# A change to a kernel

A Trainium2 kernel in raw Bass. Each change is traced through the code before it is run; then its result is given, and at the end why.

## The inputs

From the reference program:

~~~python
D_MODEL = 1024
BATCH = 1
SEQ = 256
DEPTH = 1
HEAD_DIM = 64
MOBA_HEADS = 8
DSA_HEADS = 8
N_HEADS = MOBA_HEADS + DSA_HEADS
MIX_WIDTH = N_HEADS * HEAD_DIM
MOBA_WIDTH = MOBA_HEADS * HEAD_DIM
DSA_WIDTH = DSA_HEADS * HEAD_DIM
MOBA_BLOCK = 256
MOBA_TOPK = 3
IDX_HEADS = 4
IDX_DIM = 64
DSA_TOPK_MAX = 256
N_BUCKETS = 32
MAX_DISTANCE = 4096
PEER_HEADS = 8
PEER_NKEYS = 128
PEER_EXPERTS = PEER_NKEYS * PEER_NKEYS
PEER_DKEY = 256
PEER_TOPK = 16
Q_CHUNK = 128
T_CHUNK = 128
EPS = 1e-6
PROJ_SIZES = (MOBA_WIDTH, MOBA_WIDTH, MOBA_WIDTH, DSA_WIDTH, DSA_WIDTH, DSA_WIDTH,
              IDX_HEADS * IDX_DIM, IDX_DIM, IDX_HEADS)
PROJ_WIDTH = 3 * MOBA_WIDTH + 3 * DSA_WIDTH + IDX_HEADS * IDX_DIM + IDX_DIM + IDX_HEADS
DEPTH_2 = 2
N_MIXERS = 2
ROPE_THETA = 10000.0
NORM_EPS = 1e-6
Q_BLOCK = 128
NSA_Q_HEADS = D_MODEL // HEAD_DIM
NSA_KV_HEADS = 4
NSA_GROUP = NSA_Q_HEADS // NSA_KV_HEADS
CMP_BLOCK = 32
CMP_STRIDE = 16
CMP_HIDDEN = 4 * HEAD_DIM
SEL_BLOCK = 64
def setup_inputs(seed=0):
    out = dict(first_inputs(seed))
    for name, value in second_inputs(seed + 1).items():
        if name != "x":
            out[name + "_2"] = value
    return out
def setup_inputs(seed=0):
    import zlib
    import numpy as np
    out = dict(_drawn_inputs(seed))
    spreads = {}
    factors = {'norm_attn': 7.068,
     'norm_ffn': 6.368,
     'norm_final': 7.559,
     'nsa_phi_b1_2': 44.17,
     'nsa_phi_b2_2': 41.144,
     'swa_sinks_2': 12.721,
     'ada_b_2': 3.611,
     'norm_g_2': 2.931,
     'nsa_cmp_pe_2': 4.271}
    for name, (base, spread) in spreads.items():
        noise = np.random.default_rng([zlib.crc32(name.encode()), seed]).standard_normal(out[name].shape)
        drawn = base * np.exp(spread * noise) if base else spread * noise
        out[name] = __import__('jax').numpy.asarray(drawn.astype(out[name].dtype))
    for name, factor in factors.items():
        out[name] = (out[name] * factor).astype(out[name].dtype)
    return out
~~~

## The kernel

This version passes the check below. Parts that the changes do not touch are left out, as marked.

~~~python
from contextlib import ExitStack
import numpy as np
import concourse.bass as bass
from concourse import mybir
F32 = mybir.dt.float32
F32R = mybir.dt.float32r
BF16 = mybir.dt.bfloat16
I32 = mybir.dt.int32
U32 = mybir.dt.uint32
ALU = mybir.AluOpType
ACT = mybir.ActivationFunctionType
AX = mybir.AxisListType.X
P = 128
D = 1024
DB = D // P
T = 256
# ... lines 17 to 30 left out
STREAM = [
# ... lines 32 to 35 left out
    ("nsa", 16),
# ... lines 37 to 52 left out
BY_DVE = [FIRST_CHUNK[name] + i for name, first, n in [("qk1", 0, 2), ("wq", 0, 2), ("v", HIGHS, NKEYS + 2), ("mlp2", 0, 2), ("mlp2", HIGHS, 64 + 2),
                                                    ("mlp3", 0, 2), ("mlp3", HIGHS, 64)] for i in range(first, n)]
# ... lines 55 to 58 left out
ADA_VECS = 18
# ... lines 60 to 66 left out
def shape_constants():
# ... lines 68 to 92 left out
    first = [16, 23, 32, 46, 64, 91, 128, 182]
    for m in range(ROW_COLS):
        d = T - 1 - m
        if d >= 0:
            rows[d if d < 16 else 15 + sum(d >= f for f in first), m] = 1
# ... lines 98 to 100 left out
A_XN = 0
A_QK = 2048
A_V = 6656
A_Y = 8704
A_BIAS = 10752
A_P = 14848
# ... lines 107 to 115 left out
A_ACC = 24576
# ... lines 117 to 120 left out
ADA_START = [A_P, A_P + D, A_PT, A_PT + D, A_Y, A_Y + D]
STARTS = len(ADA_START)
ADA_MIXER1, ADA_OUT1 = [A_Y, A_Y + D], [A_XN, A_XN + D]
A_QP = 2048
A_S = 28672
A_CAND = 26624
A_EQ = 24576
A_VALS = 24064
A_IDXF = 23808
A_SMALL = 22528
SMALL_BLOCK = A_SMALL // T
# ... lines 132 to 149 stand in the diff
A_WG = 26624
A_W2 = 27008
A_W2D = 27264
A_PE = 27520
A_B1R = 23808
A_HIDT = 24320
A_B2K = 27556
A_B2V = 27560
A_SINK = 27624
A_NF = 27648
A_HIDDEN = 8192
A_HIDDEN_LOW = 9216
# ... lines 162 to 171 stand in the diff
    with ctx:
        def sb(name, shape, dt=F32):
            return ctx.enter_context(nc.sbuf_tensor(name, shape, dt))
        class Sem(dict):
            def __missing__(self, name):
                self[name] = ctx.enter_context(nc.semaphore(name))
                return self[name]
        S = Sem()
        place, size = {}, 0
        for name, n in [("arena", NKEYS * T), ("ring", SLOTS * D), ("high", HIGHS * D), ("ht", DB * T), ("hth", DB * T)]:
# ... lines 182 to 185 left out
        def at(name, where, shape, dt=F32, offset=0):
            return nc.alloc_sbuf_tensor_at(name, shape, dt, offset=base + place[where] + offset)
        arena = at("arena", "arena", [P, NKEYS * T])
        HIDH = at("hidden_high", "arena", [P, HIDS, T], F32R, 4 * A_HIDDEN)
        HIDL = at("hidden_low", "arena", [P, HIDS, T], F32R, 4 * A_HIDDEN_LOW)
        narrow = at("narrow_parts", "arena", [P, 2, DB, 68], F32R, 4 * A_NARROW)
        ring = at("ring", "ring", [P, SLOTS, D])
        WL = at("weights_low", "ring", [P, SLOTS, D], F32R)
        WH = at("weights_high", "high", [P, HIGHS, D], F32R)
        HT = at("ht", "ht", [P, DB, T])
        HTL = at("ht_low", "ht", [P, DB, T], F32R)
        HTH = at("ht_high", "hth", [P, DB, T], F32R)
        onehot = sb("onehot", [P, ONEHOTS, 2, 4, P])
        ada_acc = at("ada_acc", "ht", [P, D])
        ga_parts = at("ga_parts", "ht", [P, 2, 2, T], F32R, 4 * D)
        ga_more = at("ga_more", "arena", [P, 2, 2, T], F32R, 4 * A_P)
        ada_ring = at("ada_ring", "hth", [P, 2, D])
# ... lines 203 to 210 left out
        ada_b = sb("ada_b", [P, ADA_VECS, DB])
        norms = sb("norms", [P, 10, DB])
        mod = sb("mod", [P, ADA_VECS, DB])
        scl = sb("scl", [P, 6, DB])
        gate = sb("gate", [P, 4, DB])
# ... lines 216 to 225 left out
        banks = ctx.enter_context(nc.psum_tensor("banks", [P, 8, 512], F32))
        bias_rows = nc.dram_tensor("bias_rows", (16, ROW_COLS), F32, kind="Internal")
        ident = const[:, C_IDENT:C_IDENT + P]
        ones = const[:, C_ONES:C_ONES + 16]
        iota = const[:, C_IOTA:C_IOTA + P]
        iota16 = const[:, C_IOTA:C_IOTA + 16]
        def A(first, *shape):
            n = int(np.prod(shape))
            v = arena[:, first:first + n]
            if len(shape) == 2:
                return v.rearrange("p (a b) -> p a b", a=shape[0])
            if len(shape) == 3:
                return v.rearrange("p (a b c) -> p a b c", a=shape[0], b=shape[1])
            if len(shape) == 4:
                return v.rearrange("p (a b c d) -> p a b c d", a=shape[0], b=shape[1], c=shape[2])
            return v
# ... lines 242 to 246 left out
        XN = A(A_XN, TT, D)
        ZN = A(A_Y2, TT, D)
# ... lines 249 to 251 left out
        def gate_columns(n):
            if n == 1:
                return ada_ring[:, 0, :].rearrange("p (b t) -> p b t", b=DB)
            return A(A_SQ if n else A_Y, DB, P)
        def gate_rows(n):
            if n == 1:
                return ada_ring[:, 1, :]
            return A(A_Y2 + (n % 2) * D if n else A_Y + D, D)
        def y_banks(t):
            return banks[:, 2 * t:2 * t + 2, :].rearrange("p a b -> p (a b)")
        def y_wait(engine, n, t, hf):
            if t and hf:
                engine.wait_ge(S["chunk_used"], LAST_OF_Y[n] + 1)
            else:
                engine.wait_ge(S["y_part"], 3 * n + 2 * t + hf + 1)
        def y_part(t, hf):
            return banks[:, 2 * t + hf, :]
        cols = [slice(0, 512), slice(512, D)]
        def xt_bank(n, b):
# ... lines 271 to 278 stand in the diff
            return ga_parts[:, j % 2]
        def x_group(n, t, hf):
            if n in (1, 2):
                return 4 + 4 * t + 2 * (n - 1) + hf + 1
            return 4 * n + 2 * t + hf + 1
        def rms_count(n, t):
            return 2 * 2 + 2 * t + (n - 2) + 1 if n in (2, 3) else TT * n + t + 1
        SQUARED = {0: 0, 1: 2, 2: 6, 3: 6, 4: 10, 5: 14, 6: 18}
        HALVED = [1, 4, 5, 6]
        BIAS = A(A_BIAS, 16, T)
        PR = A(A_P, 2, 4, T)
# ... lines 290 to 295 left out
        ACC1 = A(A_ACC, 6, D)
# ... lines 297 to 300 left out
        Q2 = A(A_Q, DB, T)
        RAW = A(A_RAW, 3, T)
        KD = A(A_KD, 8, T)
        KC, VC = A(A_KC, 2, T), A(A_VC, 2, T)
        Z = A(A_Z, 2, 4, T)
        WIN = A(A_WIN, 2, 16, 60)
        VV = A(A_VV, TT, 512)
        HID = A(A_HID, 4, 60)
# ... lines 309 to 315 left out
        GATE = A(A_GATE, 2, 48)
# ... lines 317 to 322 left out
        def plan(kinds, unit0, step0, order=lambda s: 0):
            steps, unit = [], unit0
            for g in range(4):
                for t in range(TT):
                    ks = kinds(g)
                    for n, kind in enumerate(ks):
                        steps.append(dict(kind=kind, unit=unit, t=t, g=g, first=n == 0, last=n == len(ks) - 1))
# ... lines 330 to 333 left out
        att2 = plan(lambda g: ["sel", "win", "cmp"], 8, 8, lambda s: (s["g"], s["g"] == 0 and s["last"]))
# ... lines 335 to 338 left out
        OUTS = {}
        n_out = 0
        for name, n in [("qk1", 18), ("wq", 16), ("u", NKEYS), ("nsa", 16), ("up2", 32), ("swa", 9), ("up3", 32)]:
            OUTS[name] = n_out
            n_out += n
        ROPE2, ROPE3 = len(ROPES2), len(ROPES3)
        block = ctx.enter_context(nc.Block())
        @block.sync
        def _(sp):
# ... lines 348 to 412 left out
            ahead = chunk["nsa"]
# ... lines 414 to 458 left out
            for t in range(TT):
                for hf in range(2):
                    sp.wait_ge(S["x_ready"], x_group(6, t, hf))
# ... lines 462 to 464 left out
        def _(pool):
# ... lines 466 to 485 left out
            lows(chunk["nsa"] + 2, chunk["phi"])
# ... lines 487 to 494 left out
        def _(pe):
# ... lines 496 to 534 left out
            def norm_transpose(n, between=lambda: None):
                for t in range(TT):
                    if t:
                        between()
                    pe.wait_ge(S["xn_ready"], TT * n + t + 1)
                    for b in range(DB):
                        m = pe.transpose(xt(n, b)[:, tile[t]],
                                         (XN2 if n == 2 else XN)[:, t, b * P:(b + 1) * P], ident)
                        if t == TT - 1 and b % 2:
                            m.then_inc(S["xt_ready"], 1)
            def y_ready(units, k):
                pe.wait_ge(S["y_low_ready"], units + 2 * (k // 2) + 2)
# ... lines 547 to 549 left out
            def ada_columns(accs, call):
                n = len(accs)
                for b in range(DB):
                    for v, acc in enumerate(accs):
                        at = b * n + v
                        m = pe.matmul(banks[:, SUM_BANK[call], at:at + 1], acc[:, b * P:(b + 1) * P], ones[:, 0:1],
                                      start=True, stop=True)
                m.then_inc(S["ada_summed"], 1)
            def ada_row_half(accs, bank, hf):
                n = len(accs)
                for v, acc in enumerate(accs):
                    m = pe.matmul(banks[0:n, bank + hf, :], one_of[:, 5 - v:5 - v + n], acc[:, hf * 512:(hf + 1) * 512],
                                  start=v == 0, stop=v == n - 1)
                if hf:
                    m.then_inc(S["ada_rows_ready"], 1)
            def ada_rows(accs, call):
                if call:
                    pe.wait_ge(S["mod_ready"], call)
                for hf in range(2):
                    ada_row_half(accs, 4, hf)
            def ada_turned(n, call):
                pe.wait_ge(S["ada_rows_taken"], ROW_CALLS.index(call) + 1)
                for b in range(DB):
                    m = pe.transpose(banks[:, SUM_BANK[call], b * n:(b + 1) * n], A(ADA_ROWS[call], D)[0:n, b * P:(b + 1) * P], ident[0:n, 0:n])
                m.then_inc(S["ada_summed"], 1)
# ... lines 575 to 609 left out
            def scores(s, keys, queries):
# ... lines 611 to 619 left out
                for j in range(4):
                    h = 4 * g + j
                    hp = half[h % 2]
                    pe.matmul(outs[j], queries(s, h)[hp, tile[t]], keys(s, h)[hp, 0:w], start=j < 2, stop=False,
                              skip_group_check=True)
                for j in range(4):
                    o, last = outs[j], outs[j][:, w - P:w] if w >= P else None
                    if kind in ("moba", "dsa"):
                        m = pe.matmul(o, flip, BIAS[:, 4 * g + j, T - w:T], start=False, stop=kind == "moba",
                                      skip_group_check=True)
                    if kind == "dsa":
                        m = pe.matmul(o, ident_b[:], sel_b[:, t, 0:w], start=False, stop=True, skip_group_check=True)
                    if kind in ("sel", "win"):
                        m = pe.matmul(last, ident_b[:], mask_b[:, 0, P:T], start=False, stop=True, skip_group_check=True)
                    if kind == "swa":
                        m = pe.matmul(o, ident_b[:], mask_b[:, 1, T - w:T], start=False, stop=True, skip_group_check=True)
                    if kind == "cmp":
                        m = pe.matmul(o, ident_b[:], cmp_b[:, t, 0:w], start=False, stop=True, skip_group_check=True)
# ... lines 638 to 649 left out
            def values(s, vals):
                n, t, g, w, u = s["n"], s["t"], s["g"], width(s), s["unit"]
                pe.wait_ge(S["pt_taken"], n + 1)
                if s["first"] and u >= 2:
                    pe.wait_ge(S["y_low_ready"], u - 1)
                kts = -(-w // P)
                for jj in range(2):
                    for kt in range(kts):
                        ww = min(P, w - kt * P)
                        for j in (2 * jj, 2 * jj + 1):
                            m = pe.matmul(banks[half[j % 2], 6 + u % 2, (j // 2) * P:(j // 2 + 1) * P],
                                          vals(s, 4 * g + j, kt)[0:ww], PT[0:ww, n % 2, j, kt, :],
                                          start=s["first"] and j < 2 and kt == 0, stop=s["last"] and kt == kts - 1,
                                          skip_group_check=True)
                m.then_inc(S["values_done"], 1)
            def attention(steps, keys, queries, vals, beside={}):
                for s in steps[:2]:
                    scores(s, keys, queries)
                if -1 in beside:
                    beside[-1]()
                for i, s in enumerate(steps):
                    if i + 2 < len(steps):
                        scores(steps[i + 2], keys, queries)
                    if i:
                        values(steps[i - 1], vals)
                    probs_transpose(s)
                    if i in beside:
                        beside[i]()
                values(steps[-1], vals)
# ... lines 679 to 685 left out
            for k in range(DB):
                if k == 3:
                    bias_by_distance()
                    norm_transpose(0)
# ... lines 690 to 696 left out
            for b in range(DB):
                pe.matmul(banks[:, 5, 2 * b + 1:2 * b + 2], ACC1[:, 1, b * P:(b + 1) * P], ones[:, 0:1], start=True, stop=True)
            pe.wait_ge(S["row_taken"], 1)
            for b in range(DB):
                m = pe.transpose(banks[:, 5, 2 * b:2 * b + 1], A(ADA_ROWS[0], D)[0:1, b * P:(b + 1) * P], ident[0:1, 0:1])
            m.then_inc(S["ada_summed"], 1)
# ... lines 703 to 729 left out
            attention(att1, lambda s, h: QK[:, (4 if s["kind"] == "moba" else 8) + h // 2, :],
                      lambda s, h: QK[:, (0 if s["kind"] == "moba" else 4) + h // 2, :],
                      lambda s, h, kt: V1[:, kt, h * HD:(h + 1) * HD])
            ada_turned(1, 1)
            deep("out1", 8, D, ready=lambda k: y_ready(0, k), y=0, rows_after=[(0, 2)])
            def summed_1():
                pe.wait_ge(S["ada_used"], ADA_BEFORE["peer"])
                ada_columns([ACC1[:, v, :] for v in range(3, 5)], 2)
            pe.wait_ge(S["gate_rows_taken"], 1)
            norm_transpose(1, summed_1)
# ... lines 740 to 754 left out
            u0, o0 = chunk["u"], OUTS["u"]
            with pe.Fori(0, WOVEN // SLOTS) as r:
                for s in range(SLOTS):
                    out = out_bank(o0 + s, r * SLOTS)
                    chunk_blocks(u0 + s, out, h_rhs, more=r * SLOTS)
# ... lines 760 to 769 left out
            def woven(i, more=0):
                out = out_bank(o0 + WOVEN + i, more)
                chunk_blocks(u0 + WOVEN + i, out, h_rhs, more=more, middle=lambda: gates(2 * i, more * 2))
# ... lines 773 to 778 left out
            for j in range(WOVEN + GROUPS // 2, NKEYS):
                chunk_blocks(u0 + j, out_bank(o0 + j), h_rhs)
            v0 = chunk["v"]
            def expert(j, t, first, last, w):
                x = gated(j)
                for hf in range(2):
                    m = passes(y_part(t, hf), (x[:, 0, tile[t]], x[:, 1, tile[t]]), columns_of(w, hf * 512, 512), first, last,
                               skip_group_check=True)
# ... lines 787 to 789 left out
            def experts(j, first, more=0):
                w = arrived_split(v0 + j, more)
                pe.wait_ge(S["ga_low_ready"], more + (j + 1))
                for t in range(TT):
                    m = expert(j, t, first, False, w)
# ... lines 795 to 805 left out
            for j in range(NKEYS - SLOTS, NKEYS - LEAD):
                experts(j, False)
                if j == NKEYS - 8:
                    ada_turned(1, 3)
                if j == NKEYS - 5:
                    broadcast_gate(1)
            for t in range(TT):
                for j in range(NKEYS - LEAD, NKEYS):
                    w = arrived_split(v0 + j)
                    pe.wait_ge(S["ga_low_ready"], j + 1)
                    m = expert(j, t, False, j == NKEYS - 1, w)
                    if t:
                        m.then_inc(S["chunk_used"], 1)
            def rope(units, u0, raw0, more):
                for i, (raw, kind, par) in enumerate(units):
                    u = u0 + i
# ... lines 822 to 829 stand in the diff
                                  start=True, stop=True)
                        m = pe.matmul(banks[:, u % 4, T:2 * T], rotdups[:, par, :], x,
                                      start=True, stop=True)
# ... lines 833 to 845 stand in the diff
                for m in (n - 1,):
                    for i, u in by.get(m, []):
                        rope([u], u0 + i, OUTS[name], 0)
            def mlp(name, norm):
                c0, o0, h0 = chunk["mlp" + name], OUTS["up" + name], 32 * (int(name) - 2)
                def up(c, n, more=None, ready=None):
                    chunk_blocks(c, out_bank(n, more), h_rhs, more=0 if more is None else more * 2, ready=ready)
                def down_tile(w, j, t, first, last):
                    for hf in range(2):
                        m = passes(y_part(t, hf), (HIDH[:, j % HIDS, tile[t]], HIDL[:, j % HIDS, tile[t]]),
                                   columns_of(w, hf * 512, 512), first, last)
# ... lines 857 to 859 left out
                def down(c, j, first=False, more=0):
                    w = arrived_split(c, more * 2)
                    pe.wait_ge(S["hidden_ready"], more + (h0 + j + 1))
                    for t in range(TT):
                        m = down_tile(w, j, t, first, False)
                    m.then_inc(S["chunk_used"], 1)
                up(c0, o0, ready=lambda k: h_ready(norm, k))
                for j in range(4):
                    up(c0 + 1 + 2 * j, o0 + 1 + j)
                    down(c0 + 2 + 2 * j, j, first=j == 0)
                with pe.Fori(0, 6) as r:
                    for j in range(4, 8):
                        up(c0 + 1 + 2 * j, o0 + 1 + j, more=r * 4)
                        down(c0 + 2 + 2 * j, j, more=r * 4)
                for j in range(29, 32):
                    up(c0 + 28 + j, o0 + j)
                for t in range(TT):
                    for j in range(32 - LEAD, 32):
                        w = arrived_split(c0 + 32 + j)
                        pe.wait_ge(S["hidden_ready"], h0 + j + 1)
# ... lines 880 to 895 stand in the diff
                for k in range(DB):
                    m = passes(banks[:, 4, t * P:t * P + 48], h_tile(k, t), (WGH[:, k, :], WGL[:, k, :]),
                               k == 0, k == DB - 1)
            m.then_inc(S["gate_ready"], 1)
            pe.wait_ge(S["out_taken"], OUTS["nsa"] + 16)
            deep("nsa_v", 4, 512, per=2, bank=6)
            def phi_hidden():
                pe.wait_ge(S["windows_ready"], 4)
                pe.wait_ge(S["phi_loaded"], 16 * 7)
                pe.wait_ge(S["vv_taken"], 2)
                for q in range(4):
# ... lines 907 to 909 left out
                    for l in range(4):
                        for kv in range(2):
                            m = pe.matmul(banks[window_rows[kv], 7, 0:T], WIN[:, kv, 4 * q + l, :],
                                          ring[:, (c + kv) % SLOTS, l * T:(l + 1) * T], start=q == 0 and l == 0, stop=False,
                                          skip_group_check=True)
# ... lines 915 to 917 left out
                for kv in range(2):
                    m = pe.matmul(banks[window_rows[kv], 7, 0:T], ones_row[0:1, 0:60], A(A_B1R, 2, T)[0:1, kv, :],
                                  start=False, stop=True, skip_group_check=True)
                m.then_inc(S["phi_done"], 1)
            def phi_turned():
# ... lines 923 to 931 left out
            def phi_out():
# ... lines 933 to 935 left out
                for g in range(4):
# ... lines 937 to 940 left out
                    m = pe.matmul(o, ones[0:1, 0:N_CMP], A(A_B2V, HD)[0:1, :], start=False, stop=True)
                m.then_inc(S["cmp_ready"], 1)
            pe.wait_ge(S["rope_done"], ROPE2)
            pe.wait_ge(S["gate_taken"], 1)
            def keys2(s, h):
                g = s["g"]
                if s["kind"] == "cmp":
                    return A(A_KCC, 64)[:, g * N_CMP:(g + 1) * N_CMP]
                return KD[:, g + (4 if s["kind"] == "win" else 0), :]
            def vals2(s, h, kt):
                g = s["g"]
                if s["kind"] == "cmp":
# ... lines 953 to 959 stand in the diff
                ada_columns([A(A_ACC3[v], D) for v in vecs], call)
            pe.wait_ge(S["gate_rows_taken"], 4)
            norm_transpose(3, lambda: summed_3(ADA_BEFORE["mlp2"], (12, 13), 6))
            mlp("2", 3)
            norm_transpose(4, lambda: summed_3(ADA_BEFORE["mlp2"] + 4 * DB, (14, 17), 7))
            roped_product("swa", 9, ROPES3, ROPE2, 4)
            w = arrived_split(chunk["swa"] + 9)
            for t in range(TT):
                for k in range(DB):
                    m = passes(banks[:, 4, t * P:(t + 1) * P], h_tile(k, t), columns_of(w, k * P, P), k == 0, k == DB - 1)
# ... lines 970 to 972 left out
            attention(att3, lambda s, h: KD[:, h // 8, :], lambda s, h: Q2[:, h // 2, :],
# ... lines 974 to 976 left out
            norm_transpose(5, lambda: summed_3(ADA_BEFORE["mlp2"] + 4 * DB, (15, 16), 8))
            mlp("3", 5)
        @block.scalar
        def _(act):
            def square_sum(n, t):
                if n:
                    act.wait_ge(S["x_ready"], x_group(n - 1, t, 1))
# ... lines 984 to 991 left out
            def x_squares(n, t):
                junk = XN[:, t, :] if n == 1 else SQUARES
                part, at = 72 + 2 * (n % 2) + t, 2 * n + t
                for hf in range(2):
                    act.wait_ge(S["x_ready"], x_group([0, 3, 4, 5][HALVED.index(n)], t, hf))
                    to = at if hf else part
# ... lines 998 to 1001 left out
                act.activation(small[:, 16 + at:17 + at], small[:, at:at + 1], ACT.Sqrt,
                               scale=1.0 / D, bias=small[:, part + 4:part + 5]).then_inc(S["rms_ready"], 1)
            def y_squares(k, t):
                at = 2 * (k % 2) + t
                part, rest, bias, rms = (small[:, i + at:i + at + 1] for i in (48, 64, 68, 52))
# ... lines 1007 to 1015 left out
            def take_ada(n, call):
                act.wait_ge(S["ada_rows_ready"], ROW_CALLS.index(call) + 1)
                bank = SUM_BANK[call] - 1
                act.activation(A(ADA_ROWS[call], D)[0:n, :], banks[0:n, bank:bank + 2, :].rearrange("p a b -> p (a b)"), ACT.Copy)\
                    .then_inc(S["ada_rows_taken"], 1)
# ... lines 1021 to 1031 left out
            def scaled(n):
# ... lines 1033 to 1038 left out
                for b in range(6):
                    act.wait_ge(S["xt_ready"], DB // 2 * n + b // 2 + 1)
                    act.activation(HT[:, b, :], xt(n, b), ACT.Identity,
                                   scale=scl[:, n, b:b + 1], bias=mod[:, v, b:b + 1]).then_inc(S["ht_by_act"], 1)
# ... lines 1043 to 1078 left out
            def attention(steps, first=lambda i: None, beside=lambda i: None):
                exps(steps[0])
                for i, s in enumerate(steps):
                    first(i)
                    if i:
                        take_probs(steps[i - 1])
                    beside(i)
                    if i > 1 and steps[i - 2]["last"]:
                        take_values(steps[i - 2])
                    if i + 1 < len(steps):
                        exps(steps[i + 1])
                take_probs(steps[-1])
                for s in steps[-2:]:
                    if s["last"]:
                        take_values(s)
# ... lines 1094 to 1096 left out
            for dst, src in [(ada_b[:], a["ada_b"]), (norms[:], a["norms"]), (valid[:], a["const"][:, C_VALID:C_VALID + 4])]:
# ... lines 1098 to 1108 left out
            act.activation(A(ADA_ROWS[0], D)[0:1, :], banks[0:1, 6:8, :].rearrange("p a b -> p (a b)"), ACT.Copy)\
# ... lines 1110 to 1139 left out
            take_ada(1, 1)
            attention(att1)
# ... lines 1142 to 1171 left out
            def experts(first, last):
# ... lines 1173 to 1176 left out
                for j in range(first * SLOTS, (first + 1) * SLOTS):
                    take_gelu(c0 + j, o0 + j, GA[:, j, :], None)
                if last == first + 1:
                    return
                with act.Fori(first + 1, last) as r:
# ... lines 1182 to 1237 left out
            take_ada(1, 3)
# ... lines 1239 to 1243 left out
                    act.activation([SIN, COS][f], [SIN, COS][f], ACT.Sin).then_inc(S["tables_ready"], 1)
                if j == NKEYS - 6:
                    load_roots()
                if j == NKEYS - 5:
                    take_gate(1)
            used(chunk["v"] + NKEYS - 4)
            square_sum(2, 0)
            square_sum(3, 0)
            used(chunk["v"] + NKEYS - 3)
            used(chunk["v"] + NKEYS - 2)
# ... lines 1254 to 1260 stand in the diff
                last_unit[raw] = i
            for m in range(16):
                used(chunk["nsa"] + m)
                o = OUTS["nsa"] + m
                if m in (2, 3):
                    dst, scale = VC[:, m - 2, :], 1.0
                else:
                    dst, scale = RAW[:, m % 3, :], 0.125 if 4 <= m < 12 else 1.0
                    if m >= 3 and m - 3 in last_unit:
                        act.wait_ge(S["rope_done"], last_unit[m - 3] + 1)
                act.activation(dst, banks[:, 6 + o % 2, 0:T], ACT.Copy, scale=scale).then_inc(S["out_taken"], 1)
                if m == 5:
                    act.wait_ge(S["rope_done"], 2)
                    for kv, src in ((0, KC), (1, VC)):
                        if kv:
                            act.wait_ge(S["out_taken"], OUTS["nsa"] + 4)
# ... lines 1277 to 1292 left out
            def beside_att2(i):
                if i == 2:
                    act.wait_ge(S["cmp_ready"], 1)
                    act.activation(A(A_KCC, 60), banks[:, 7, 0:60], ACT.Identity, bias=A(A_B2K, 1)).then_inc(S["cmp_taken"], 1)
                    act.activation(A(A_VCC, T)[0:N_CMP, :], banks[0:N_CMP, 7, T:2 * T], ACT.Copy).then_inc(S["cmp_taken"], 1)
                if i >= len(att2) - HIGHS:
                    used(chunk["phi"] + 8 + i - len(att2))
            attention(att2, take_hidden, beside_att2)
# ... lines 1301 to 1319 left out
            def branch_end(k, first):
                y_squares(k, 0)
                used(first)
                x_squares(4 + k, 0)
                used(first + 1)
                y_squares(k, 1)
                used(first + 2)
                x_squares(4 + k, 1)
                scaled(3 + k)
                used(first + 3)
# ... lines 1330 to 1346 left out
            attention(att3)
            act.wait_ge(S["branch_gate_ready"], 4)
# ... lines 1349 to 1354 left out
        def _(dve):
# ... lines 1356 to 1360 left out
            def add_ada(k, w, acc, layer):
                x = csilu[:, layer, k:k + 1]
                if k:
                    m = dve.scalar_tensor_tensor(out=acc, in0=w, scalar=x, in1=acc, op0=ALU.mult, op1=ALU.add)
                else:
                    m = dve.tensor_scalar(acc, w, x, None, ALU.mult)
                m.then_inc(S["ada_used"], 1)
            def mod_columns(vs, call):
                n = len(vs)
                vecs = slice(vs[0], vs[-1] + 1, vs[1] - vs[0] if n > 1 else 1)
# ... lines 1371 to 1377 stand in the diff
                add_ada(i % DB, A(slots[i % 2], D), acc, layer)
            def branch_gate(n):
                layer, kind = divmod(n, 2)
                dve.scalar_tensor_tensor(out=gate[:, n - 2, :], in0=mod[:, 6 * layer + (G2 if kind else G1), :], scalar=1.0,
                                         in1=norms[:, branch_row(n) + 1, :], op0=ALU.add, op1=ALU.mult)\
                    .then_inc(S["branch_gate_ready"], 1)
            def branch_row(n):
                layer, kind = divmod(n, 2)
                return 2 + 4 * (layer - 1) + 2 * kind
            def scale_column(n, norm_row):
                layer, kind = divmod(n, 2)
                v = 6 * layer + (SC2 if kind else SC1)
                dve.scalar_tensor_tensor(out=scl[:, n, :], in0=mod[:, v, :], scalar=1.0, in1=norms[:, norm_row, :],
                                         op0=ALU.add, op1=ALU.mult).then_inc(S["scl_ready"], 1)
# ... lines 1392 to 1394 left out
            def norm(k, t):
# ... lines 1396 to 1399 left out
            def x_bias(n, t):
                part = 72 + 2 * (n % 2) + t
                dve.wait_ge(S["act_sums"], SQUARED[n] + 2 * t + 1)
                dve.tensor_scalar(small[:, part + 4:part + 5], small[:, part:part + 1], 1.0 / D, EPS, ALU.mult, ALU.add)\
# ... lines 1404 to 1408 left out
            def shift_banks(n):
# ... lines 1410 to 1412 left out
                for b in (6, 7):
                    dve.wait_ge(S["xt_ready"], DB // 2 * n + b // 2 + 1)
                    dve.tensor_scalar(HT[:, b, :], xt(n, b), scl[:, n, b:b + 1],
                                      mod[:, v, b:b + 1], ALU.mult, ALU.add).then_inc(S["ht_by_dve"], 1)
# ... lines 1417 to 1428 left out
            def maxima(s):
# ... lines 1430 to 1440 left out
                dve.tensor_tensor(dsink[:, n % 2, :], sink, negmax[:, n % 2, :], ALU.add).then_inc(S["sink_shifted"], 1)
            def scale_probs(s):
# ... lines 1443 to 1445 left out
                if kind == "swa":
                    link(dve.tensor_tensor(sums[:, n % 2, :], sums[:, n % 2, :], dsink[:, n % 2, :], ALU.add))
# ... lines 1448 to 1460 left out
            def attention(steps, beside=lambda i: None):
                maxima(steps[0])
                for i, s in enumerate(steps):
                    if i > 2 and steps[i - 3]["last"]:
                        y_low(steps[i - 3])
                    if i + 1 < len(steps):
                        maxima(steps[i + 1])
                    scale_probs(s)
                    beside(i)
                for s in steps[-3:]:
                    if s["last"]:
                        y_low(s)
# ... lines 1473 to 1480 left out
            link(dve.tensor_scalar(ctmp[:], ctmp[:], 1.0, None, ALU.add))
# ... lines 1482 to 1484 left out
            for k in range(DB):
                if k == 2:
                    for t in range(TT):
                        norm(0, t)
                if k == 5:
                    dve.wait_ge(S["rows_ready"], 1)
                    dve.tensor_tensor(A(A_R, ROW_COLS)[0:16, :], banks[0:16, 4, 0:ROW_COLS],
                                      A(A_E, 2 * ROW_COLS)[0:16, ROW_COLS:2 * ROW_COLS], ALU.add).then_inc(S["rows_taken"], 1)
# ... lines 1493 to 1498 left out
            mod_columns([0, 1], 0)
            scale_column(0, 0)
# ... lines 1501 to 1523 left out
            for t in range(TT):
# ... lines 1525 to 1528 left out
                for h in range(1, 4):
                    link(dve.scalar_tensor_tensor(out=sc, in0=rel(t, h), scalar=iw[:, t, h:h + 1], in1=sc,
                                                  op0=ALU.mult, op1=ALU.add))
                link(dve.tensor_tensor(sc[:, w - P:w], sc[:, w - P:w], diag, ALU.add))
# ... lines 1533 to 1544 left out
            attention(att1, ada_att1)
            def spread_gate(n):
                column = mod[:, G2 if n else G1, :] if n < 2 else gate[:, n - 2, :]
# ... lines 1548 to 1551 left out
            def residual1(k, t):
# ... lines 1553 to 1556 left out
                for hf in range(2):
                    dve.wait_ge(S["y_gated1"], 4 * k + 2 * t + hf + 1)
                    dve.tensor_tensor(X[:, t, cols[hf]], y_part(t, hf), X[:, t, cols[hf]], ALU.add).then_inc(S["x_ready"], 1)
            mod_columns([2], 1)
# ... lines 1561 to 1563 left out
            for t in range(TT):
# ... lines 1565 to 1568 left out
                norm(1, t)
            mod_columns([3, 4], 2)
            scale_column(1, 1)
# ... lines 1572 to 1587 left out
            for t in range(TT):
# ... lines 1589 to 1595 left out
                link(dve.tensor_tensor(cand, hv[:, :, 0, :].unsqueeze(3).to_broadcast([P, 8, 16, 16]),
                                       hv[:, :, 1, :].unsqueeze(2).to_broadcast([P, 8, 16, 16]), ALU.add))
# ... lines 1598 to 1603 left out
                for i, (op, k) in enumerate([(ALU.logical_shift_right, 4), (ALU.bitwise_and, 15)]):
# ... lines 1605 to 1610 left out
                    link(dve.tensor_reduce(picks[t][i], eq, AX, ALU.add))
                dve.wait_ge(S["top_exp"], t + 1)
                link(dve.tensor_reduce(small[:, 48:56], tops[t], AX, ALU.add))
# ... lines 1614 to 1683 left out
            with dve.Fori(0, 6) as r:
                for s in range(2 * DB):
                    gated_low(SLOTS + s, r * (2 * DB))
                    low(chunk["v"] + SLOTS + s + 2, r * (2 * DB))
                    if s % 2 == 0:
# ... lines 1689 to 1691 left out
                        add_ada(k, ada_ring[:, k % 2, :], arena[:, bass.ds(r * D + A_ACC2[0], D)], 1)
# ... lines 1693 to 1697 left out
            def phases():
# ... lines 1699 to 1703 left out
                for f, r in enumerate([SIN, COS]):
                    link(dve.tensor_scalar(rnd, ang, float(1 / (2 * np.pi)), 0.25 * f, ALU.mult, ALU.add))
                    yield
                    link(dve.tensor_scalar(rnd, rnd, magic, None, ALU.add))
# ... lines 1708 to 1710 left out
                    link(dve.scalar_tensor_tensor(out=r, in0=rnd, scalar=-c1, in1=ang, op0=ALU.mult, op1=ALU.add))
                    yield
                    link(dve.scalar_tensor_tensor(out=r, in0=rnd, scalar=-c2, in1=r, op0=ALU.mult, op1=ALU.add))
                    yield
                    link(dve.scalar_tensor_tensor(out=r, in0=rnd, scalar=-c3, in1=r, op0=ALU.mult, op1=ALU.add))
                    yield
                    if f:
                        link(dve.tensor_scalar(r, r, float(np.pi / 2), None, ALU.add))
# ... lines 1719 to 1722 left out
            for j in range(8 + 12 * DB, NKEYS):
# ... lines 1724 to 1728 left out
                if j == NKEYS - 7:
                    mod_columns([5], 3)
                    spread_gate(1)
            for t in range(TT):
                residual1(1, t)
                dve.wait_ge(S["nf_loaded"], 16)
                for hf in range(2):
                    dve.wait_ge(S["x_ready"], x_group(1, t, hf))
                    dve.tensor_tensor(ZN[:, t, cols[hf]], X[:, t, cols[hf]], A(A_NF, D)[:, cols[hf]], ALU.mult)\
                        .then_inc(S["x_ready"], 1)
                if t == 0:
                    low(chunk["nsa"])
                dve.wait_ge(S["rms_ready"], rms_count(2, t))
                dve.tensor_scalar(small[:, 14 + t:15 + t], small[:, 4 + t:5 + t], EPS / D, EPS * EPS, ALU.mult, ALU.add)\
                    .then_inc(S["eps_scaled"], 1)
                norm(3, t)
            def rope(units, u0, dst, only=None):
                for i, (raw, kind, par) in enumerate(units):
                    if only is not None and i not in only:
                        continue
                    u = u0 + i
                    dve.wait_ge(S["rotated"], u + 1)
                    t1, t2 = A(A_T1, T), A(A_T2, T)
                    x = banks[:, u % 4, 0:T] if kind == "k" else RAW[:, raw % 3, :]
                    if u:
                        dve.wait_ge(S["rope_done"], u)
# ... lines 1755 to 1771 stand in the diff
            rope(ROPES2, 0, lambda i: KC[:, i, :] if i < 2 else Q2[:, i - 2, :] if i < 10 else KD[:, i - 10, :])
            dve.wait_ge(S["phi_loaded"], 16 * 7)
            for kv in range(2):
                dve.wait_ge(S[f"z_loaded{kv}"], 64)
                for half_window in range(2):
                    first = 16 * half_window
                    pairs = Z[:, kv, :, first:first + 16 * N_CMP].rearrange("p h (n c two) -> p c h n two", c=8, two=2)[:, :, :, :, 0]
                    emb = A(A_PE, 2, 16)[:, kv, 8 * half_window:8 * half_window + 8]
                    dve.tensor_tensor(WIN[:, kv, 8 * half_window:8 * half_window + 8, :].rearrange("p c (h n) -> p c h n", h=4),
                                      pairs, emb.unsqueeze(2).unsqueeze(2).to_broadcast([P, 8, 4, N_CMP]), ALU.add)\
                        .then_inc(S["windows_ready"], 1)
            dve.wait_ge(S["gate_taken"], 1)
            link(dve.tensor_scalar(GATE, GATE, 1.0, None, ALU.add))
            link(dve.reciprocal(GATE, GATE))
            dve.tensor_scalar(GATE[:, 0, 0:48:3], GATE[:, 0, 0:48:3], valid[:, 0:1], None, ALU.mult).then_inc(S["gates2_ready"], 1)
            dve.wait_ge(S["gates2_ready"], 1)
            def ada_third(step):
                if step == 1:
                    dve.wait_ge(S["hid_turned"], 2)
                    dve.tensor_copy(A(A_HID, 240), banks[:, 7, T:T + 240]).then_inc(S["hid_taken"], 1)
                if step % 3 != 2:
# ... lines 1793 to 1798 stand in the diff
                    dve.wait_ge(S["y_sums"], 4 * k + 2 * t + hf + 1)
                    dve.tensor_tensor(XN[:, t, cols[hf]], y_part(t, hf), gate_rows(2 + k)[:, cols[hf]], ALU.mult)\
                        .then_inc(S["y_gated"], 1)
                dve.wait_ge(S["y_rms"], TT * k + t + 1)
                at = 2 * (k % 2) + t
                r = small[:, 36 + at:37 + at]
                link(dve.reciprocal(r, small[:, 52 + at:53 + at]))
                for hf in range(2):
                    dve.wait_ge(S["y_gated"], 4 * k + 2 * t + hf + 1)
                    dve.scalar_tensor_tensor(out=X[:, t, cols[hf]], in0=XN[:, t, cols[hf]], scalar=r, in1=X[:, t, cols[hf]],
                                             op0=ALU.mult, op1=ALU.add).then_inc(S["x_ready"], 1)
            def branch_end(k, first):
                for t in range(TT):
                    residual2(k, t)
                    x_bias(4 + k, t)
                    if t == 0:
                        low(first)
                    norm(4 + k, t)
                mod_columns([[12, 13], [14, 17], [15, 16]][k], 6 + k)
                if k == 2:
                    scale_column(5, branch_row(5))
                low(first + 1)
                shift_banks(3 + k)
            def ada_mlp(i, r=None):
                first = A_ACC3[15] + i // DB * D
                acc = A(first, D) if r is None else arena[:, bass.ds(r * D + first, D)]
                ada_piece(i, ADA_BEFORE["mlp2"] + i, "ada_mlp", ADA_LAYER3, acc, 1,
# ... lines 1826 to 1866 left out
            scale_column(4, branch_row(4))
            hidden("2")
            branch_end(1, chunk["swa"])
            for n in (4, 5):
                branch_gate(n)
            rope(ROPES3, ROPE2, lambda i: KD[:, i, :] if i < 2 else Q2[:, i - 2, :])
            dve.wait_ge(S["sink_loaded"], 16)
            attention(att3)
# ... lines 1875 to 1880 left out
def kernel(**inputs):
# ... lines 1882 to 1914 left out
    ada = ada.reshape(ADA_VECS, DB, P, D)[ADA_ORDER].reshape(-1, P, D)
    const, rows = shape_constants()
    b2 = w["nsa_phi_b2_2"][0]
    arrays = {
        "x": w["x"], "stream": stream, "ada": ada, "const": const, "rows": rows,
        "cvec": by_partition(np.concatenate([w["c"], w["c_2"]]), 2, DB),
        "ada_b": by_partition(np.concatenate([w["b_ada"], w["ada_b_2"]]), ADA_VECS, DB),
# ... lines 1922 to 1938 left out
~~~

## The check

Each version is built for the chip and then run in the instruction-level simulator with its race detector on. The run must end, and the outputs must be finite and agree with the reference within bounds. A version can fail by a data race, a semaphore race, a deadlock, NaN or inf, wrong values, a read of memory that it has not written, or a refusal by the build. The simulator fills memory that was never written with NaN and refuses most reads of bytes that still belong to an earlier tile.

## Change 1, to the kernel above

~~~diff
--- before.py
+++ after.py
@@ -132,18 +132,18 @@
 ROPES2 = ([(m, "r", 0) for m in (0, 1, *range(4, 12))] + [(m, "k", par) for m in range(12, 16) for par in range(2)])
 ROPES3 = [(0, "k", 0), (0, "k", 1)] + [(m, "r", 0) for m in range(1, 9)]
 A_WIN = 21760
-A_Q = 2560
-A_RAW = 4608
-A_KD = 5376
-A_KC = 7424
-A_VC = 7936
-A_Z = 8448
-A_VV = 10496
-A_Y2 = 12288
-A_HID = 11520
-A_KCC = 11776
-A_VCC = 11840
-A_GATE = 12096
+A_Q = 3072
+A_RAW = 5120
+A_KD = 5888
+A_KC = 7936
+A_VC = 8448
+A_Z = 8960
+A_VV = 11008
+A_Y2 = 12800
+A_HID = 12032
+A_KCC = 12288
+A_VCC = 12352
+A_GATE = 12608
 A_T1, A_T2 = 19456, 19712
 A_SPARE = 19968
 A_SQ = 24576
@@ -162,10 +162,10 @@
 HIDS = 4
 A_RELU = 16384
 ADA_LAYER3 = [A_NF + D, A_NF + 2 * D]
-A_ACC2 = [(i + 1) * D for i in range(6)]
+A_ACC2 = [i * D for i in range(6)]
 A_ACC3 = {12: A_SPARE, 13: A_WIN + D, 15: A_WIN, 16: A_WIN + D, 14: A_WIN + 2 * D, 17: A_WIN + 3 * D}
-ADA_ORDER = [*range(14), 15, 16, 14, 17]
-ADA_ROWS = [A_Y, A_ACC + 5 * D, A_P, A_XN, A_P, A_P, A_P, A_P]
+ADA_ORDER = [*range(6), 8, 9, 10, 6, 7, 11, 12, 13, 15, 16, 14, 17]
+ADA_ROWS = [A_Y, A_ACC + 5 * D, A_P, 6 * D, A_P, A_P, A_P, A_P]
 ADA_BEFORE = dict(start=0, qk1=DB, mixer1=2 * DB, out1=3 * DB, peer=4 * DB, layer2=5 * DB, mixer2=11 * DB, mlp2=13 * DB)
 def two_blocks(nc, a):
     ctx = ExitStack()
@@ -271,8 +271,8 @@
             return b // 2 if n == 0 or b < 4 else b // 2 + 2
         def xt(n, b):
             return banks[:, xt_bank(n, b), (b % 2) * T:(b % 2 + 1) * T]
-        SUM_BANK = {0: 5, 1: 5, 2: 7, 3: 5, 4: 7, 5: 3, 6: 7, 7: 7, 8: 6}
-        ROW_CALLS = [1, 3, 5]
+        SUM_BANK = {0: 5, 1: 5, 2: 7, 3: 5, 4: 7, 5: 6, 6: 7, 7: 7, 8: 6}
+        ROW_CALLS = [1, 3]
         def gated(j):
             if isinstance(j, int) and j >= NKEYS - LEAD:
                 return ga_more[:, j - (NKEYS - LEAD)] if j < NKEYS - 2 else ga_parts[:, j % 2]
@@ -822,8 +822,6 @@
                     pe.wait_ge(S["out_taken"], raw0 + raw + 1)
                     if u >= 4:
                         pe.wait_ge(S["rope_done"], u - 3)
-                    if u == 2:
-                        pe.wait_ge(S["mod_ready"], 6)
                     x = RAW[:, raw % 3, :]
                     if kind == "k":
                         pe.matmul(banks[:, u % 4, 0:T], dups[:, par, :], x,
@@ -833,13 +831,11 @@
                     else:
                         m = pe.matmul(banks[:, u % 4, T:2 * T], rot, x, start=True, stop=True)
                     m.then_inc(S["rotated"], 1)
-            def roped_product(name, n, units, u0, norm, after_first=lambda: None):
+            def roped_product(name, n, units, u0, norm):
                 by = {}
                 for i, u in enumerate(units):
                     by.setdefault(u[0], []).append((i, u))
                 def between(m):
-                    if m == 0:
-                        after_first()
                     for i, u in by.get(m - 1, []):
                         rope([u], u0 + i, OUTS[name], 0)
                 product(name, n, h_rhs, lambda k: h_ready(norm, k), between)
@@ -880,16 +876,18 @@
                         m = down_tile(w, j, t, False, j == 31)
                         if t:
                             m.then_inc(S["chunk_used"], 1)
-            layer2_rows = [A(first, D) for first in A_ACC2[2:]]
-            def summed_2():
-                pe.wait_ge(S["x_ready"], x_group(1, 1, 1))
-                ada_row_half(layer2_rows, 2, 0)
-                ada_columns([A(first, D) for first in A_ACC2[:2]], 4)
             pe.wait_ge(S["gate_rows_taken"], 2)
-            norm_transpose(2, summed_2)
-            ada_row_half(layer2_rows, 2, 1)
+            norm_transpose(2, lambda: ada_columns([A(first, D) for first in A_ACC2[3:]], 4))
             pe.wait_ge(S["rope_loaded"], 16)
-            roped_product("nsa", 16, ROPES2, 0, 2, lambda: ada_turned(4, 5))
+            roped_product("nsa", 16, ROPES2, 0, 2)
+            def second_sums(v):
+                acc = A(A_ACC2[v], D)
+                for b in range(DB):
+                    at = T + 3 * b + v
+                    m = pe.matmul(banks[:, 6, at:at + 1], acc[:, b * P:(b + 1) * P], ones[:, 0:1], start=False, stop=True,
+                                  skip_group_check=True)
+                if v == 2:
+                    m.then_inc(S["ada_summed"], 1)
             for t in range(TT):
                 if t == 0:
                     pe.wait_ge(S["narrow_split"], 2)
@@ -953,7 +951,8 @@
                     return A(A_VCC, 4, HD)[:, g, :]
                 f = g * HD + (256 if s["kind"] == "win" else 0)
                 return VV[:, kt, f:f + HD]
-            attention(att2, keys2, lambda s, h: Q2[:, h // 2, :], vals2, {-1: phi_hidden, 0: phi_turned, 1: phi_out})
+            attention(att2, keys2, lambda s, h: Q2[:, h // 2, :], vals2, {-1: phi_hidden, 0: phi_turned, 1: phi_out,
+                                                                                    **{7 + 6 * v: lambda v=v: second_sums(v) for v in range(3)}})
             deep("out2", 8, D, ready=lambda k: y_ready(8, k), y=2, rows_after=[(2, 2), (3, 3)])
             def summed_3(used, vecs, call):
                 pe.wait_ge(S["ada_used"], used)
@@ -1254,7 +1253,6 @@
             square_sum(2, 1)
             square_sum(3, 1)
             scaled(2)
-            take_ada(4, 5)
             used(chunk["v"] + NKEYS - 1)
             last_unit = {}
             for i, (raw, kind, par) in enumerate(ROPES2):
@@ -1371,7 +1369,7 @@
                 dve.wait_ge(S["ada_summed"], call + 1)
                 dve.tensor_tensor(mod[:, vecs, :], banks[:, SUM_BANK[call], 0:n * DB].rearrange("p (b v) -> p v b", v=n),
                                   ada_b[:, vecs, :], ALU.add).then_inc(S["mod_ready"], 1)
-                dve.wait_ge(S["mod_ready"], call + 1)
+                dve.wait_ge(S["mod_ready"], call + (2 if call > 4 else 1))
             def ada_piece(i, used, landed, slots, acc, layer, more=0, landed_more=0):
                 dve.wait_ge(S[f"{landed}{i % 2}"], landed_more + 16 * (i // 2 + 1))
                 dve.wait_ge(S["ada_used"], more + used)
@@ -1755,17 +1753,17 @@
                     dve.tensor_tensor(t1, x, COS, ALU.mult)
                     link(dve.tensor_tensor(t2, banks[:, u % 4, T:2 * T], SIN, ALU.mult))
                     dve.tensor_tensor(dst(i), t1, t2, ALU.add).then_inc(S["rope_done"], 1)
-            mod_columns([6, 7], 4)
+            dve.wait_ge(S["ada_summed"], 5)
+            summed = banks[:, SUM_BANK[4], 0:3 * DB].rearrange("p (b v) -> p v b", v=3)
+            dve.tensor_tensor(mod[:, 6:8, :], summed[:, 0:2], ada_b[:, 6:8, :], ALU.add).then_inc(S["mod_ready"], 1)
+            dve.wait_ge(S["mod_ready"], 5)
             scale_column(2, branch_row(2))
+            dve.tensor_tensor(mod[:, 11:12, :], summed[:, 2:3], ada_b[:, 11:12, :], ALU.add).then_inc(S["mod_ready"], 1)
             low(chunk["nsa"] + 1)
             shift_banks(2)
             for t in range(TT):
                 normalise(2, t)
                 dve.tensor_scalar(X[:, t, :], ZN[:, t, :], small[:, 32 + t:33 + t], None, ALU.mult)
-            mod_columns([*range(8, 12)], 5)
-            scale_column(3, branch_row(3))
-            for n in (2, 3):
-                branch_gate(n)
             dve.wait_ge(S["wg_loaded"], 16)
             split_narrow(WG, WGH, WGL)
             dve.wait_ge(S["tables_ready"], 2)
@@ -1793,6 +1791,14 @@
                     i = step // 3 * 2 + step % 3
                     ada_piece(i, ADA_BEFORE["mixer2"] + i, "ada3_slot", ADA_LAYER3, A(A_ACC3[12 + i // DB], D), 1)
             attention(att2, ada_third)
+            dve.wait_ge(S["ada_summed"], 6)
+            dve.tensor_tensor(mod[:, 8:11, :], banks[:, SUM_BANK[5], T:T + 3 * DB].rearrange("p (b v) -> p v b", v=3), ada_b[:, 8:11, :], ALU.add)\
+                .then_inc(S["mod_ready"], 1)
+            dve.wait_ge(S["mod_ready"], 7)
+            for n in (2, 3):
+                branch_gate(n)
+            scale_column(3, branch_row(3))
+            dve.wait_ge(S["branch_gate_ready"], 2)
             def residual2(k, t):
                 dve.wait_ge(S["gate_rows_taken"], k + 3)
                 for hf in range(2):
~~~

### Trace

1. Diff, in order.
- Arena offsets A_Q to A_GATE and A_Y2 all move up by 512 words.
- A_ACC2 becomes 0, 1024, ..., 5120. ADA_ORDER streams vectors 8,9,10 and then 6,7,11. ADA_ROWS[3] becomes 6144.
- SUM_BANK[5] becomes 6, and ROW_CALLS loses 5.
- PE rope loses its `mod_ready` 6 wait. `roped_product` loses `after_first`.
- `summed_2` and its row halves go. `ada_columns` now sums three accumulators into bank 7, and `second_sums` is new in bank 6.
- att2 gets extra beside entries at 7, 13 and 19.
- ACT loses `take_ada(4, 5)`.
- DVE: `mod_columns` waits call+2 for calls above 4. mod 6:8 and 11 are read early, mod 8:11 after att2, and branch gates 2, 3 and scale 3 move there.

2. Layout.
- Q2 3072..5119, RAW 5120..5887, KD 5888..7935, KC ..8447, VC ..8959, Z (2048) ..11007, VV (1024) ..12031.
- HID 12032 + 240 = 12272, below 12288. KCC 12288 + 64 = 12352. VCC + 256 = 12608. GATE 12608 + 96 = 12704, below 12800.
- A_Y2 holds two rows of 1024: 12800..14847. A_P starts at 14848, so ZN, and gate rows 2 and 3, end exactly there. `ga_more` also starts at A_P and is clear of ZN.

3. Accumulators. The DVE loop uses `arena[:, bass.ds(r * D + A_ACC2[0], D)]`, so r=0 writes 0..1023, r=3 writes 3072..4095 and r=5 writes 5120..6143. In gate terms, trip r covers GA rows 4r..4r+3, where the old one covered 4r+4..4r+7. The experts have reached SLOTS+16r by then, so the new rows are consumed even earlier. ADA_ROWS[3] at 6144..7167 lies after the sixth accumulator; the union is still 0..7167, as before.

4. Vector order. Stream positions 6,7,8 carry 8,9,10 and land in accumulators 0..2; positions 9,10,11 carry 6,7,11 in accumulators 3..5. `ada_columns` writes column 3b+v. DVE views it as `(b v)` with v=3: planes 0:2 go to mod 6:8 and plane 2 to mod 11. `second_sums` writes T+3b+v and DVE reads that as v=3 into 8:11. Both agree, and ada_b is indexed by the same vector number.

5. The removed waits. `summed_2` waited for x_group(1,1,1) because rows went to banks 2 and 3, which held y of t=1. Does anything still guard those banks? The new between writes only bank 7. Rope u=2 and u=3 write banks 2 and 3 after `norm_transpose(2)` has waited xn_ready 6, which DVE raises in `norm(3, 1)`, behind `residual1(1, 1)` and its x_ready-waited reads. The `mod_ready` 6 wait guarded call 5's rows and columns in banks 2 and 3, which no longer exist. Are the accumulators finished when PE reads them? PE has waited xn_ready 5, raised far after the loop's adds, with intervening waits on DVE's own results.

6. Bank 7, call 4. DVE raises scl_ready through `scale_column(2, ...)` before it reads plane 2 from bank 7. Could PE write bank 7 under that read? ACT may start HT. OUTS["nsa"] = 18+16+128 = 162; ACT reads `banks[:, 6 + o % 2` so m=0 uses bank 6. Bank 7 is first written by m=1, after m=0 has consumed k=6 and 7, which need `ht_by_dve` from `shift_banks(2)`. That call is issued after the mod 11 read on the same strict FIFO. The `ht_by_dve` wait closes this one.

7. Accumulator overwrite. Accumulators 3..5 (3072..6143) are overwritten by Q2, RAW and KD. The first RAW write follows PE's m=0 chunk, which follows the column sums on PE, and matmuls complete in order. Accumulators 0..2 (0..3071) must survive until step 19. XN (0..2047) is written again by `residual2`, after DVE's `ada_summed` 6 wait. Q2 begins at 3072. A_NARROW and the junk of `square_sum` are in omitted lines; nothing printed puts them in 0..3071.

8. `second_sums` and written bits. att2 order: steps 0..5 are g=0, with cmp moved last, units 8 and 9. Unit 10 is steps 6..8, 11 is 9..11, 12 is 12..14, 13 is 15..17, 14 is 18..20. At i=7, `values(steps[6])` has just issued with start=True for j=0 and j=1, on both 64-partition halves of bank 6. The Trainium skill's PSUM page says such a start clears the bits of the whole 2 KiB bank on the quadrants written, not the data. So columns 256+3b have clear bits and start=False overwrites. At i=13, unit 12's start clears again; v=0 data stays and v=1 overwrites its own columns. At i=19 unit 14 does the same for v=2. Attention values use only columns 0:256, whose bits these writes do not change.

9. Bank 6 collisions. Unit 10's first values wait y_low_ready 9, so unit 8 has been read out. ACT reads unit 10 only after step 8's values_done, and PE issues `second_sums(0)` before values 7 and 8. The same spacing holds at 13 and 19. The DVE read after att2 comes behind y_low of unit 15, hence after the readouts of unit 14. Unit 15 lives in bank 7. PE's next possible use is the gate broadcast or something behind it, and the broadcast needs gates computed after this read.

10. Counts.
- ada_summed: call 4 gives 5, v=2 gives 6, call 6 gives 7.
- mod_ready: 4, then 5 (6:8), 6 (11), 7 (8:11); call 6 makes 8 and waits 6+2 = 8. Calls 7 and 8 wait 9 and 10.
- `scale_column(2)` waits 5 before reading mod 7; branch gates wait 7, covering mod 11.
- ada_rows_ready and ada_rows_taken lose producer and consumer of call 5 together; indices 0 and 1 remain.
- scl_ready reaches 4 after att2, needed by scaled(3) and by DVE's own `shift_banks(3)`.

11. Deadlock by lateness. branch_gate_ready 2 now arrives after att2. Would ACT want it earlier? ACT's printed counterpart for layer 3, `act.wait_ge(S["branch_gate_ready"], 4)`, stands after `attention(att3)`. A layer 2 wait on ACT, if there is one, is not printed. DVE's chain needs PE only through att2's last step, which is before out2, so no printed cycle forms.

12. Operands. The new matmuls are fp32, 128 contraction, one column, with SBUF inputs and PSUM output; the new DVE adds take one PSUM input each. Legal.

13. Weighing. No printed line fails. The riskiest new access is the late column sum in bank 6, closed by the start=True of units 10, 12 and 14 just before each one. Next is the late bank 7 read, closed by `ht_by_dve` from `shift_banks(2)`. Remaining doubt sits in omitted users of words 0..3071 and 14336..14847, and an omitted early gate wait. A pass is forecast.

Verdict before the run: it passes the check (chance of passing: 77 in 100).

### Result

The version passed the check. It also gave the right result on a Trainium2 chip.

## Why change 1 passed

A near version failed with a data race:

~~~text
RaceCondition: Single-core race (core 0)
READ(gate) without proper synchronization with prior op WRITE(gate) which is DVE instruction #1504, but this READ is only synchronized with DVE instructions through #1503.
Prior Instruction I-14450 : DVE TensorScalarPtr wait:S[mod_ready]>=7 out=[dt.float32@gate_set:[[32, 128], [1, 8]]] in=[dt.float32@mod_set+64:[[144, 128], [1, 8]], 1, dt.float32@norms_set+24:[[80, 128], [1, 8]]] op0=AluOpType.add reverse0=False op1=AluOpType.mult reverse1=False apply_transpose=False is_tensor_scalar_addr=False is_scalar_tensor_tensor=True is_tensor_tensor_scan=False negate_second_output=False  update:S[branch_gate_ready]++1
[cut]
~~~

From that version to this one:

~~~diff
--- before.py
+++ after.py
@@ -166,5 +166,5 @@
 A_ACC3 = {12: A_SPARE, 13: A_WIN + D, 15: A_WIN, 16: A_WIN + D, 14: A_WIN + 2 * D, 17: A_WIN + 3 * D}
 ADA_ORDER = [*range(6), 8, 9, 10, 6, 7, 11, 12, 13, 15, 16, 14, 17]
-ADA_ROWS = [A_Y, A_ACC + 5 * D, A_P, A_XN, A_P, A_P, A_P, A_P]
+ADA_ROWS = [A_Y, A_ACC + 5 * D, A_P, 6 * D, A_P, A_P, A_P, A_P]
 ADA_BEFORE = dict(start=0, qk1=DB, mixer1=2 * DB, out1=3 * DB, peer=4 * DB, layer2=5 * DB, mixer2=11 * DB, mlp2=13 * DB)
 def two_blocks(nc, a):
@@ -885,5 +885,5 @@
                 for b in range(DB):
                     at = T + 3 * b + v
-                    m = pe.matmul(banks[:, 6, at:at + 1], acc[:, b * P:(b + 1) * P], ones[:, 0:1], start=True, stop=True,
+                    m = pe.matmul(banks[:, 6, at:at + 1], acc[:, b * P:(b + 1) * P], ones[:, 0:1], start=False, stop=True,
                                   skip_group_check=True)
                 if v == 2:
@@ -1799,4 +1799,5 @@
                 branch_gate(n)
             scale_column(3, branch_row(3))
+            dve.wait_ge(S["branch_gate_ready"], 2)
             def residual2(k, t):
                 dve.wait_ge(S["gate_rows_taken"], k + 3)
~~~

The easiest place to break was the `gate` hand-off. The old code computed both branch gates before attention, and later DVE self-waits such as `dve.wait_ge(S["gates2_ready"], 1)` covered them. Now `branch_gate(2)` and `branch_gate(3)` run after `attention(att2, ada_third)`, close to their use.

The near version's message names a write with in=`mod_set+64` (vector 8), `norms_set+24` (row 3), and output at the start of `gate`. That is `branch_gate(2)`. The unnamed reader is likely DVE's `spread_gate`, which reads `gate[:, n - 2, :]`. `dve.wait_ge(S["branch_gate_ready"], 2)` closes this for both gates. The rule comes from the message: the read was synchronized only through #1503. The Trainium skill's VectorE page likewise says that the DRAIN does not protect a same-engine read-after-write, but also that one intervening op removed the measured staleness. Here `branch_gate(3)` and `scale_column(3, ...)` intervene, so chip harm from this race alone is unproven.

Two other lines differ, both not run alone. `start=False` keeps `second_sums` from clearing bank 6's bits in the middle of a unit's accumulation (PSUM page). Each sum instead finds bits cleared by units 10, 12 and 14. `6 * D` puts call 3's row at 6144..7167. At `A_XN` it would overwrite accumulator 0, words 0..1023, which now stays live until `second_sums(0)`.

The trace in hindsight. Steps 8 and 3 decided two of the real risks: bank 6's bits, with `second_sums` following the first values of units 10, 12 and 14 at steps 7, 13 and 19, and the row's new place at 6144..7167. Recounted, `mod_ready` 5, 6, 7 and then 8 at call 6 holds.

The trace missed the risk that the near version hit. Step 10 checks only the inputs of the branch gates, and step 11 treats `branch_gate_ready` as an ACT question. Neither follows the DVE write of `gate` to its next DVE read, nor names the added wait.

Step 3's GA row mapping and step 9's "next possible use is the gate broadcast" rest on left-out lines. The pass settles, for the simulated run, the doubts about omitted users of words 0..3071 and 14336..14847 and about an early gate wait.

To carry over. When a small vector's computation is moved next to its use on the same VectorE queue, list the self-waits that used to lie between write and read, and find the one that now covers the last write. When an accumulator's life is lengthened, also check later writes to its words and start flags in its PSUM bank.
